# A change to a kernel

A Trainium2 kernel in raw Bass. Each change is traced through the code before it is run; then its result is given, and at the end why.

## The inputs

From the reference program:

~~~python
D_MODEL = 1024
BATCH = 1
SEQ = 256
DEPTH = 2
DEC_BATCH = 8
DEC_SEQ = 8
PAST_LEN = 2048
PAGE_SIZE = 128
HEAD_DIM = 64
ROT_DIM = HEAD_DIM // 4
ROPE_THETA = 500000.0
DIL_PAIRS = ((128, 1), (512, 4), (2048, 16))
N_GROUPS_A = 3
HEADS_PER_GROUP_A = 4
A_OUT = HEADS_PER_GROUP_A * HEAD_DIM
N_HEADS_B = 8
N_KV_B = 2
GQA_B = N_HEADS_B // N_KV_B
WINDOW_B = 128
B_Q = N_HEADS_B * HEAD_DIM
B_KV = N_KV_B * HEAD_DIM
IN_COLS = N_GROUPS_A * 3 * A_OUT + B_Q + 2 * B_KV + 2 * D_MODEL
D_FF = ((8 * D_MODEL // 3 + 127) // 128) * 128
BLK = 128
NORM_EPS = 1e-6
NEG = -1e30
SCALE = HEAD_DIM ** -0.5
kernel_name = "hybrid_dilated_sinkgqa_macaron_decode_step"
_drawn_inputs = setup_inputs
def setup_inputs(seed: int = 0) -> dict:
    key = jax.random.key(seed)
    ks = iter(jax.random.split(key, 24))
    f32 = jnp.float32
    def nrm(shape, scale):
        return jax.random.normal(next(ks), shape, f32) * scale
    def gain(shape):
        return 1.0 + 0.05 * jax.random.normal(next(ks), shape, f32)
    inp = {}
    inp["x_prompt"] = nrm((BATCH, SEQ, D_MODEL), 1.0)
    inp["x_sample"] = nrm((DEC_BATCH, DEC_SEQ, D_MODEL), 1.0)
    inp["cache_a1"] = nrm((DEPTH, DEC_BATCH, min(DIL_PAIRS[0][0], PAST_LEN), 2, HEADS_PER_GROUP_A, HEAD_DIM), 1.0)
    inp["cache_a2"] = nrm((DEPTH, DEC_BATCH, min(DIL_PAIRS[1][0], PAST_LEN), 2, HEADS_PER_GROUP_A, HEAD_DIM), 1.0)
    inp["cache_a3"] = nrm((DEPTH, DEC_BATCH, min(DIL_PAIRS[2][0], PAST_LEN), 2, HEADS_PER_GROUP_A, HEAD_DIM), 1.0)
    inp["cache_b"] = nrm((DEPTH, DEC_BATCH, min(WINDOW_B, PAST_LEN), 2, N_KV_B, HEAD_DIM), 1.0)
    inp["norm_ffn1"] = gain((DEPTH, D_MODEL))
    inp["ffn1_gate"] = nrm((DEPTH, D_MODEL, D_FF), D_MODEL ** -0.5)
    inp["ffn1_up"] = nrm((DEPTH, D_MODEL, D_FF), D_MODEL ** -0.5)
    inp["ffn1_down"] = nrm((DEPTH, D_FF, D_MODEL), D_FF ** -0.5)
    inp["norm_mix"] = gain((DEPTH, D_MODEL))
    inp["w_in"] = nrm((DEPTH, D_MODEL, IN_COLS), D_MODEL ** -0.5)
    inp["sinks"] = nrm((DEPTH, N_HEADS_B), 0.5)
    inp["w_branch_a"] = nrm((DEPTH, A_OUT, D_MODEL), A_OUT ** -0.5)
    inp["w_branch_b"] = nrm((DEPTH, B_Q, D_MODEL), B_Q ** -0.5)
    inp["w_out"] = nrm((DEPTH, D_MODEL, D_MODEL), D_MODEL ** -0.5)
    inp["norm_ffn2"] = gain((DEPTH, D_MODEL))
    inp["ffn2_gate"] = nrm((DEPTH, D_MODEL, D_FF), D_MODEL ** -0.5)
    inp["ffn2_up"] = nrm((DEPTH, D_MODEL, D_FF), D_MODEL ** -0.5)
    inp["ffn2_down"] = nrm((DEPTH, D_FF, D_MODEL), D_FF ** -0.5)
    inp["norm_final"] = gain((D_MODEL,))
    return inp
def setup_inputs(seed=0):
    import zlib
    import numpy as np
    out = dict(_drawn_inputs(seed))
    spreads = {}
    factors = {'sinks': 8.0}
    for name, (base, spread) in spreads.items():
        noise = np.random.default_rng([zlib.crc32(name.encode()), seed]).standard_normal(out[name].shape)
        drawn = base * np.exp(spread * noise) if base else spread * noise
        out[name] = __import__('jax').numpy.asarray(drawn.astype(out[name].dtype))
    for name, factor in factors.items():
        out[name] = (out[name] * factor).astype(out[name].dtype)
    return out
~~~

## The kernel

This version passes the check below. Parts that the changes do not touch are left out, as marked.

~~~python
from contextlib import ExitStack
import numpy as np
import concourse.bass as bass
from concourse import mybir
F32 = mybir.dt.float32
F32R = mybir.dt.float32r
ALU = mybir.AluOpType
ACT = mybir.ActivationFunctionType
P = 128
DEPTH = 2
D = 1024
SEQ = 256
NB, NT = 8, 8
TOK = SEQ + NB * NT
HD = 64
KD = D // P
F = ((8 * D // 3 + 127) // 128) * 128
KF = F // P
DILS = ((128, 1), (512, 4), (2048, 16))
NG = len(DILS)
SCALE = HD ** -0.5
EPS = 1e-6
NEG = -1e30
HALF = 32
CT = 13
WIN = 128
UT = 8
RAW = 4
RING = 4
DN_TILES = (6, 5, 6, 5)
DN_K0 = (0, 6, 11, 17)
BR_TILES = 6
N_IN = 40
U_GU = (0, 132)
U_DN = (44, 176)
U_IN, U_BR, U_WO = 76, 116, 124
NU = 208
START_UNITS = (0, 2, 5, 7)
XPARTS = 4
R_GU, R_DN = (0, 68), (44, 112)
R_BR, R_WO = 52, 60
NR = 120
COLS = [("k", 3, 0), ("v", 3, 0)] + [("q", 3, c) for c in range(4)]
for _g in range(NG):
    COLS += [(_k, _g, _c) for _k in "qkv" for _c in range(2)]
COLS += [(_k, 0, _m) for _m in range(KD) for _k in ("ga", "gb")]
assert len(COLS) == N_IN
KV_UNITS = [u for u, c in enumerate(COLS) if c[0] in "kv"]
K_UNITS = [u for u in KV_UNITS if COLS[u][0] == "k"]
QK_UNITS = [u for u, c in enumerate(COLS) if c[0] in "qk"]
G_UNITS = [u for u, c in enumerate(COLS) if c[0] in ("ga", "gb")]
def qk_slot(kind, g, c):
    if g == 3:
        return 0 if kind == "k" else 1 + c
    return (5 if kind == "q" else 11) + 2 * g + c
def v_slot(g, c):
    return 6 if g == 3 else 2 * g + c
ITEMS = [("B", c, t) for c in range(4) for t in range(2)] + [("SB", h, 0) for h in range(2)]
ITEMS += [("A", h, t) for h in range(2) for t in range(2)] + [("SA", h, 0) for h in range(2)]
ITEMS += [("A", h, t) for h in range(2, 4) for t in range(2)]
NI = len(ITEMS)
SA0 = ITEMS.index(("SA", 0, 0))
NSC = NI - 2
KV_RING = 3
N_KV = 1 + 4 * CT
K_FULL = (0, CT, CT + 1)
N_QM = CT + 2
def mixer_steps():
    steps, unit_at, tile_at = [], [0], [1]
    def unit(with_tile=False):
        u = unit_at[0]
        if u == N_IN:
            return
        unit_at[0] += 1
        steps.append(("U", u))
        if with_tile:
            INNER[u] = tile_at[0]
            tile()
        rows(u - 2)
        if u - 1 in G_UNITS:
            steps.append(("G", u - 1))
    def rows(u):
        if u in KV_UNITS:
            steps.append(("R", u))
    def tile():
        n = tile_at[0]
        if steps[-2:] == [("O", p - 2), ("W", p - 2)] and ("Q", 1) in steps[-4:]:
            return
        if n < N_KV:
            tile_at[0] += 1
            steps.append(("K" if n <= 2 * CT else "V", n))
            if n == CT:
                steps.extend([("E", 1), ("Q", 1)])
            if n == 3 * CT:
                steps.append(("Y", SA0))
    for _ in range(7):
        unit()
    for p in range(NI + 2):
        if p == 10:
            while unit_at[0] < 25:
                unit()
            steps.append(("Q", 0))
        tiles = 10 <= p <= SA0 or p >= SA0 + 2
        if p == SA0 + 1:
            while tile_at[0] <= 2 * CT:
                tile()
        if p < NI:
            steps.append(("S", p))
        if p == 10:
            rows(unit_at[0] - 1)
        if 1 <= p <= NI:
            steps.append(("N", p - 1))
        if tiles and p not in (10, SA0 + 2):
            tile()
        unit(tiles and p not in (10, SA0 + 2))
        if p < 7:
            unit()
        if tiles and p != SA0 + 2:
            tile()
        if 1 <= p <= NI:
            steps.append(("T", p - 1))
        if p == 6:
            steps += [("KB", 0), ("E", 0)]
        if tiles and p not in (10, SA0 + 2):
            tile()
        if 2 <= p:
            steps.append(("O", p - 2))
            if ITEMS[p - 2][0] != "SA":
                steps.append(("W", p - 2))
        if tiles:
            tile()
        if ("Y", SA0) in steps[:-1] and ("X", SA0) not in steps:
            steps += [("X", SA0), ("W", SA0)]
    while tile_at[0] < N_KV:
        tile()
    steps.append(("Y", SA0 + 1))
    unit()
    steps += [("X", SA0 + 1), ("W", SA0 + 1)]
    while unit_at[0] < N_IN:
        unit()
    steps.append(("G", N_IN - 1))
    return steps
INNER = {}
STEPS = mixer_steps()
OUT_ORDER = [n for _k, n in STEPS if _k == "W"]
def cache_load_places():
    at, last = {}, 0
    for kind, n in STEPS:
        if kind == "U":
            last = n
        if kind in ("KB", "K", "V"):
            at[n] = last - (n in INNER.values())
    return [12, 14, 15] + [min(at[n - KV_RING] + 7, 55) for n in range(KV_RING, N_KV)]
KV_PLACE = cache_load_places()
C_COS, C_SIN = 0, TOK
C_MA = 2 * TOK
C_MB = C_MA + NG * SEQ
C_SA = C_MB + SEQ
N_SA = NG * (P + HALF)
C_SB = C_SA + N_SA
N_SB = P + HALF
C_ID = C_SB + N_SB
N_C = C_ID + P
def constants():
    c = np.zeros((P, N_C), np.float32)
    rot = HD // 4
    half = rot // 2
    inv = np.float32(500000.0) ** (-(np.arange(half, dtype=np.float32) * np.float32(2.0) / np.float32(rot)))
    pos = np.concatenate([np.arange(SEQ), np.tile(2048 + np.arange(NT), NB)]).astype(np.float32)
# ... lines 170 to 190 left out
    b = (np.arange(P) // NT % 4)[:, None]
    c[:, C_SB:C_SB + P] = np.where(r > t, 0, NEG)
    c[:, C_SB + P:C_SB + N_SB] = np.where((nb == b) & (s <= t), 0, NEG)
    c[:, C_ID:C_ID + P] = np.eye(P, dtype=np.float32)
    return c
BK_KV = 2
BK_S = 3
BK_T = 5
BK_O = 7
BK_DN = 4
BK_WO = 5
BK_BR = ((0, 1), (3, 4))
def build(nc, a):
    ctx = ExitStack()
    with ctx:
        def sb(name, shape, dt=F32, where=ctx):
            return where.enter_context(nc.sbuf_tensor(name, shape, dt))
        def sem(name):
            return ctx.enter_context(nc.semaphore(name))
# ... lines 210 to 263 left out
        ps = ctx.enter_context(nc.psum_tensor("ps", [P, 8, 512], F32))
# ... lines 265 to 291 left out
        rope_done = sem("rope_done")
# ... lines 293 to 295 left out
        kvt_done = sem("kvt_done")
        kvtok_done = sem("kvtok_done")
# ... lines 298 to 305 left out
        sts_done = sem("sts_done")
# ... lines 307 to 315 left out
        s_pts = sem("s_pts")
        s_new = sem("s_new")
        s_pv = sem("s_pv")
# ... lines 319 to 328 left out
        ident = const[:, C_ID:C_ID + P]
        def at(v):
            return bass.ds(v, 1)
        def plain(eng):
            eng.sem_inc(passed, 1)
        def segments(i):
            kind, _, t = ITEMS[i]
            return {"B": (P * (t + 1), 2), "A": (NG * P * (t + 1), 1), "SB": (N_SB, 2), "SA": (N_SA, 1)}[kind]
        def out_place(i, o):
            kind, h, t = ITEMS[i]
            if kind == "B":
                return o[:, 2 + h, t * P:(t + 1) * P], ps[:, BK_O, 0:P]
            if kind == "A":
                r = slice(HD * (h % 2), HD * (h % 2 + 1))
                return o[r, h // 2, t * P:(t + 1) * P], ps[r, BK_O, 0:P]
            s0 = SEQ + HALF * h
            return o[:, 2:6, s0:s0 + HALF], ps[:, BK_O, 0:P].rearrange("p (c n) -> p c n", c=4)
        def out_halves(half, hh, o):
            r = slice(HD * hh, HD * (hh + 1))
            s0 = SEQ + HALF * half
            src = ps[r, BK_O, 0:2 * (P + 2 * NT)].rearrange("p (c n) -> p c n", c=2)[:, :, 0:P]
            src = src.rearrange("p c (b x) -> p c b x", b=4)[:, :, :, NT * hh:NT * (hh + 1)]
            return o[r, 0:2, s0:s0 + HALF].rearrange("p c (b n) -> p c b n", b=4), src
        def wait_slot_used(eng, L, n):
            m = n - 2
            if m >= 0 and ITEMS[m][0] == "SA":
                eng.wait_ge(s_new, L * 2 + m - SA0 + 1)
            elif m >= 0:
                eng.wait_ge(s_pv, L * NI + OUT_ORDER.index(m) + 1)
        def score_number(n):
            return n if n < SA0 else n - 2
        def kvc_wait(eng, L, n):
            s = n % KV_RING
            per_layer = (N_KV - s + KV_RING - 1) // KV_RING
            eng.wait_ge(kvc_in[s], (L * per_layer + n // KV_RING + 1) * 16)
        def strided(ap, offset, dims):
            return bass.AP(tensor=ap.tensor, offset=ap.offset + offset, ap=[list(ap.ap[0])] + [list(d) for d in dims])
        @block.sync
        def _(sp):
# ... lines 368 to 376 left out
            def load_at(L, base, i, step, s, src, tiles):
                sp.wait_ge(wlo_done, L * NU + i * step + base + s + 1)
                sp.dma_start(raw[:, (base + s) % RAW, 0:tiles * P], src).then_inc(raw_in[(base + s) % RAW], 16)
            def one(ap):
                return ap.rearrange("o p n -> (o p) n")
            def ffn_loads(L, f):
                wg, wu, wd = (a[f"ffn{f + 1}_{k}"] for k in ("gate", "up", "down"))
                def group(i, copy):
                    for s in range(4):
                        w = (wg, wu)[s % 2]
                        load_at(L, U_GU[f], i, 4, s, one(w[at(L * KF + 2 * i + s // 2), :, :]), UT)
                        if copy is not None:
                            rows = slice(s * P // 4, (s + 1) * P // 4)
                            sp.dma_start(one(big_o[at(L), at(copy), f, rows, :].rearrange("l b k n -> (l b) k n")),
                                         one(big[at(L), at(copy), f, rows, :].rearrange("l b k n -> (l b) k n")))\
                                .then_inc(copy_out, 16)
# ... lines 393 to 411 left out
            def store_kv(L, n):
# ... lines 413 to 415 left out
                heads = P * c
                sp.wait_ge(kvtok_done, L * 14 + n + 1)
                if kind == "k":
                    nk = K_UNITS.index(KV_UNITS[n])
# ... lines 420 to 432 left out
                for half in range(2):
                    to = dst[at(L), 4 * half:4 * half + 4, :, kv, heads:heads + P].rearrange("l b t f -> (l b) t f")
                    sp.dma_start(to, new[:, half, :]).then_inc(done, 16)
            def mixer_loads(L):
                w_in, w_br, w_out = a["w_in"], a["w_branch"], a["w_out"]
                for v in range(N_IN + 2 * KD):
                    if v < N_IN:
                        load_at(L, U_IN, 0, 0, v, one(w_in[at(L * N_IN + v), :, :]), UT)
                    elif v < N_IN + KD:
                        load_at(L, U_IN, 0, 0, v, one(w_br[at(L * KD + v - N_IN), :, :]), BR_TILES)
                    else:
                        load_at(L, U_IN, 0, 0, v, one(w_out[at(L * KD + v - N_IN - KD), :, :]), UT)
                    if v == 12:
                        sp.wait_ge(unit_used, L * NU + RING + U_IN)
                        sp.dma_start(vb[:, :, :], vpre_b(L)).then_inc(vb_in, 16)
                    for n in range(N_KV):
                        if KV_PLACE[n] == v:
                            if n == 0:
                                src = a["kcache_b"][at(L), :, :]
# ... lines 452 to 455 left out
                            if n >= KV_RING:
                                sp.wait_ge(kvc_used, L * N_KV + n - KV_RING + 1)
                            sp.dma_start(kvc[:, n % KV_RING, :], one(src)).then_inc(kvc_in[n % KV_RING], 16)
                    for n, u in enumerate(KV_UNITS):
                        if u + 8 == v:
                            store_kv(L, n)
                    if 14 <= v < 22:
# ... lines 463 to 467 left out
                        sp.dma_start(to[at(L), rows, :, :].rearrange("l k b n -> (l k) b n"),
                                     src[at(L), rows, :, :].rearrange("l k b n -> (l k) b n")).then_inc(copy_out, 16)
                sp.wait_ge(v_out, (L + 1) * (7 * 48))
                plain(sp)
# ... lines 472 to 475 left out
            def vpre_b(L):
                return a["vcache_b"][at(L), :, :, :].rearrange("l p b f -> (l p) b f")
# ... lines 478 to 497 left out
        def _(pe):
            def product(out, slot, tile, hi, lo, first, last):
                w0, w1 = (w[:, slot, tile * P:(tile + 1) * P] for w in (whi, wlo))
                pe.matmul(out, w0, hi, start=first, stop=False)
                pe.matmul(out, w0, lo, start=False, stop=False)
                return pe.matmul(out, w1, hi, start=False, stop=last)
            def sum_squares(n):
                pe.wait_ge(ssq_done, (n + 1) * (KD + 1))
                pe.matmul(ps[:, BK_O, 0:TOK], ones[:, :], ssq[:, :], start=True, stop=True).then_inc(ms_ready, 1)
# ... lines 507 to 522 left out
                def gate_up(i, units):
                    for s in units:
                        pe.wait_ge(wlo_done, L * NU + i * 4 + U_GU[f] + s + RAW + 1)
                        pe.wait_ge(taken, L * NR + i * 4 + R_GU[f] + s + 1)
                        for k in range(KD):
                            mm = product(ps[:, s, 0:TOK], s, k, xhi[:, k, :], xlo[:, k, :], k == 0, k == KD - 1)
                        mm.then_inc(unit_used, 1)
                def first_gate_up(s):
                    pe.wait_ge(taken, L * NR + R_GU[f] + s + 1)
                    return ps[:, s, 0:TOK]
                def down(i, first):
                    for o in range(2):
                        pe.wait_ge(taken, L * NR + i * 2 + R_DN[f] + o + RING - 1)
                        for s in range(4):
                            pe.wait_ge(wlo_done, L * NU + i * 8 + U_DN[f] + 4 * o + s + RAW + 1)
                            for n in range(DN_TILES[s]):
                                k = DN_K0[s] + n
                                if first and o == 0:
                                    pe.wait_ge(actlo_done, L * 2 * KF + f * KF + 2 + k + 1)
                                mm = product(ps[:, BK_DN + o, 0:TOK], s, n, act_hi[:, k, :], act_lo[:, k, :],
                                             k == 0, k == KF - 1)
                            mm.then_inc(unit_used, 1)
# ... lines 545 to 551 left out
            def mixer_products(L):
                def scores(i):
                    kind, h, t = ITEMS[i]
                    if i >= 1:
                        pe.wait_ge(s_masked, L * NI + (SA0 if i == SA0 + 2 else i))
                    if kind == "B":
                        if i == 0:
                            pe.wait_ge(rope_done, L * 17 + 5)
                        n = P * (t + 1)
                        for j in range(2):
# ... lines 562 to 564 left out
                    elif kind == "A":
                        pe.wait_ge(rope_done, L * 17 + 17)
                        n = P * (t + 1)
                        r = slice(HD * (h % 2), HD * (h % 2 + 1))
# ... lines 569 to 573 left out
                    else:
                        pe.wait_ge(sts_done, L * 2 + 1)
                        new = slice(SEQ + HALF * h, SEQ + HALF * (h + 1))
                        for j in range(2):
# ... lines 578 to 582 left out
                    mm.then_inc(s_scores, 1)
                def transposes(i):
                    kind, h, t = ITEMS[i]
                    pe.wait_ge(s_norm, L * NI + i + 1)
                    if i >= 1:
                        pe.wait_ge(s_pts, L * NI + i)
                    if i == 6:
                        pe.wait_ge(sts_done, L * 2 + 1)
                    eb = e[:, i % 2, :]
                    if kind in ("A", "B"):
                        for n in range((NG if kind == "A" else 2) * (t + 1)):
                            mm = pe.transpose(ps[:, BK_T + n // 4, n % 4 * P:(n % 4 + 1) * P],
                                              eb[:, n * P:(n + 1) * P], ident)
                    else:
                        for n in range(2 if kind == "SB" else NG):
# ... lines 598 to 602 left out
                def values(i):
                    kind, h, t = ITEMS[i]
                    pe.wait_ge(s_pts, L * NI + i + 1)
                    if kind != "SA" and i >= 1:
                        pe.wait_ge(s_olo, L * NI + OUT_ORDER.index(i))
                    pb, nb = pts[:, i % 2, :], ptn[:, i % 2, :]
                    if kind == "B":
                        pe.wait_ge(kvtok_done, L * 14 + 2)
                        for j in range(2):
                            for kt in range(t + 1):
                                n = j * (t + 1) + kt
                                mm = pe.matmul(ps[HD * j:HD * (j + 1), BK_O, 0:P],
                                               vtok[:, kt, 6 * P + HD * j:6 * P + HD * (j + 1)],
                                               pb[:, n * P:(n + 1) * P], start=kt == 0, stop=kt == t)
                        mm.then_inc(s_pv, 1)
                    elif kind == "A":
                        pe.wait_ge(kvtok_done, L * 14 + 14)
                        for g in range(NG):
                            for kt in range(t + 1):
                                n = g * (t + 1) + kt
                                f0 = v_slot(g, h // 2) * P + HD * (h % 2)
                                mm = pe.matmul(ps[HD * (h % 2):HD * (h % 2 + 1), BK_O, 0:P],
                                               vtok[:, kt, f0:f0 + HD], pb[:, n * P:(n + 1) * P],
                                               start=n == 0, stop=n == NG * (t + 1) - 1)
                        mm.then_inc(s_pv, 1)
                    elif kind == "SB":
                        pe.wait_ge(vb_in, L * 16 + 16)
                        for j in range(2):
                            r = slice(HD * j, HD * (j + 1))
                            pe.matmul(ps[r, BK_O, 0:P], vnew[:, h, 6 * P + HD * j:6 * P + HD * (j + 1)],
                                      nb[:, j * P:(j + 1) * P], start=True, stop=False)
                            for b in range(4):
                                cols = pb[:, j * P:(j + 1) * P].rearrange("p (c n) -> p c n", c=4)[:, :, NT * b:NT * (b + 1)]
                                to = ps[r, BK_O, 0:P].rearrange("p (c n) -> p c n", c=4)[:, :, NT * b:NT * (b + 1)]
                                mm = pe.matmul(to, vb[:, 4 * h + b, r], cols, start=False, stop=b == 3)
                        mm.then_inc(s_pv, 1)
                    else:
                        pe.wait_ge(s_masked, L * NI + SA0 + 2)
                        plain(pe)
                        for g in range(NG):
                            for b in range(4):
                                mm = pe.matmul(ps[HALF * b:HALF * (b + 1), BK_KV, 2 * P * h:2 * P * (h + 1)],
                                               nb[:, g * P + HALF * b:g * P + HALF * (b + 1)],
                                               vnew[:, h, v_slot(g, 0) * P:(v_slot(g, 0) + 2) * P],
                                               start=g == 0 and h == 0, stop=False, skip_group_check=True)
                        mm.then_inc(s_new, 1)
                def cached_keys(n):
                    half, i = divmod(n - 1, CT)
                    g = 0 if i == 0 else 1 if i < 5 else 2
                    def q(b, j, c):
                        return qm[:, b, j, 2 * NT * c:2 * NT * c + HALF]
                    kvc_wait(pe, L, n)
                    if i == 0:
                        pe.wait_ge(qm_done, L * 2 + half + 1)
                        if half == 0:
                            pe.wait_ge(kvtok_done, L * 14 + 14)
                        else:
                            pe.wait_ge(sts_done, L * 2 + 2)
                    new = slice(SEQ + HALF * half, SEQ + HALF * (half + 1))
                    if i == CT - 1:
                        for gn in range(NG):
                            for c in range(2):
                                for b in range(4):
# ... lines 666 to 676 left out
                def cached_values(n):
                    half, i = divmod(n - 1 - 2 * CT, CT)
                    kvc_wait(pe, L, n)
                    if half == 1 and i == 0:
                        pe.wait_ge(osb_done, L * 2 + 1)
                    for b in range(4):
                        mm = pe.matmul(ps[HALF * b:HALF * (b + 1), BK_KV, 2 * P * half:2 * P * (half + 1)],
                                       pm[:, half, b, i, :],
                                       kvc[:, n % KV_RING, 2 * P * b:2 * P * (b + 1)],
                                       start=False, stop=i == CT - 1, skip_group_check=True)
                    mm.then_inc(kvc_used, 1)
                def output_rows(i):
                    pe.wait_ge(osb_done, L * 2 + ITEMS[i][1] + 1)
                    pe.wait_ge(s_olo, L * NI + OUT_ORDER.index(i))
                    for c in range(2):
                        mm = pe.transpose(ps[:, BK_O, c * P:(c + 1) * P], osb[:, c * P:(c + 1) * P], ident)
                    mm.then_inc(s_pv, 1)
                def cached_b():
                    kvc_wait(pe, L, 0)
                    pe.wait_ge(s_pts, L * NI + 6)
                    for j in range(2):
                        r = slice(HD * j, HD * (j + 1))
                        for b in range(NB):
                            to = ps[:, BK_T + j, b // 4 * P:(b // 4 + 1) * P].rearrange("p (c n) -> p c n", c=4)
                            mm = pe.matmul(to[:, :, NT * (b % 4):NT * (b % 4 + 1)], kvc[r, 0, b * P:(b + 1) * P],
                                           qk[r, 1:5, SEQ + NT * b:SEQ + NT * (b + 1)], start=True, stop=True)
                    mm.then_inc(kvc_used, 1)
                def token_rows(u):
                    n = KV_UNITS.index(u)
                    if COLS[u][0] == "k":
                        src = qk[:, qk_slot(*COLS[u]), :]
                        pe.wait_ge(rope_done, L * 17 + QK_UNITS.index(u) + 1)
                    else:
                        src = t1[:, u % 2, :]
                        pe.wait_ge(t1_done, L * N_IN + u + 1)
                    if n >= 1:
                        pe.wait_ge(kvtok_done, L * 14 + n)
                    pe.transpose(ps[:, BK_KV, 0:P], src[:, 0:P], ident)
                    pe.transpose(ps[:, BK_KV, P:2 * P], src[:, P:2 * P], ident)
                    pe.transpose(ps[0:HALF, BK_KV, 2 * P:3 * P], src[:, SEQ:SEQ + HALF], ident)
                    pe.transpose(ps[0:HALF, BK_KV, 3 * P:4 * P], src[:, SEQ + HALF:TOK], ident).then_inc(kvt_done, 1)
                pe.wait_ge(const_in, 32)
                for kind, n in STEPS:
                    if kind == "U" and n == 0:
                        first_units(L, U_IN, L * 3 + 1, lambda s: ps[:, s, 0:TOK])
                    elif kind == "U" and n > 1:
                        pe.wait_ge(wlo_done, L * NU + U_IN + n + RAW + 1)
# ... lines 724 to 745 left out
                for m in range(KD):
                    ba, bb = BK_BR[m % 2]
                    pe.wait_ge(wlo_done, L * NU + U_BR + m + RAW + 1)
                    if m == 0:
                        pe.wait_ge(s_olo, L * NI + NI)
                        pe.wait_ge(zs_done, L * N_IN + N_IN)
                    else:
# ... lines 753 to 757 left out
                def w_out(m, ks):
                    for k in ks:
                        mm = product(ps[:, BK_WO + m % 2, 0:TOK], m % RING, k, mhi[:, k, :], mlo[:, k, :],
                                     k == 0, k == KD - 1)
                    return mm
# ... lines 763 to 783 left out
        def _(act):
            def round_unit(L, base, i, step, s, tiles):
                act.wait_ge(unit_used, L * NU + i * step + base + s + 1)
                act.wait_ge(raw_in[(base + s) % RAW], (L * (NU // RAW) + i * (step // RAW) + (base + s) // RAW + 1) * 16)
                nc.scalar.activation(whi[:, (base + s) % RING, 0:tiles * P], raw[:, (base + s) % RAW, 0:tiles * P],
                                     ACT.Copy).then_inc(whi_done, 1)
            def root(n):
                act.wait_ge(ms_ready, n + 1)
                nc.scalar.activation(rms[:, :], ps[:, BK_O, 0:TOK], ACT.Sqrt, bias=eps[:, :], scale=1.0 / D)\
                    .then_inc(rms_done, 1)
            def round_x(norm, m, slot):
                act.wait_ge(xg_ready, norm * KD + m + 1)
                dst = xhi[:, m, :] if isinstance(m, int) else xhi[:, at(m), :].rearrange("p o n -> p (o n)")
                nc.scalar.activation(dst, xg[:, slot, :], ACT.Copy).then_inc(xhi_done, 1)
            def ffn_act(L, f):
                def gate_up(i, first, tiles):
                    if first:
                        root(L * 3 + 2 * f)
                    for s in range(4):
# ... lines 803 to 807 left out
                        if s % 2 == 1:
                            act.wait_ge(prod_done, L * 2 * KF + i * 2 + f * KF + s // 2 + 1)
                            j = i * 2 + s // 2
                            dst = act_hi[:, j, :] if isinstance(j, int) else \
                                act_hi[:, at(j), :].rearrange("p o n -> p (o n)")
                            nc.scalar.activation(dst, up_s[:, s // 2, :], ACT.Copy).then_inc(acthi_done, 1)
                def down(i, tail):
                    for o in range(2):
                        for s in range(4):
                            round_unit(L, U_DN[f] + 4, i, 8, 4 * o + s,
                                       UT if o == 1 and tail == "next" else DN_TILES[s])
                        round_x(L * 3 + 1 + 2 * f, i * 2 + o, o)
# ... lines 820 to 826 left out
            def mixer_act(L):
                act.wait_ge(const_in, 32)
                for kind, n in STEPS:
                    if kind == "U":
# ... lines 831 to 833 left out
                        if n >= 2:
                            act.wait_ge(t1_done, L * N_IN + n - 1)
                            if n - 2 in QK_UNITS:
                                act.wait_ge(shuf_done, L * 17 + QK_UNITS.index(n - 2) + 1)
                        nc.scalar.activation(zs[:, n % 2, :], ps[:, n % 2, 0:TOK], ACT.Copy).then_inc(zs_done, 1)
                        round_unit(L, U_IN + 4, 0, 0, n, UT if n + 4 < N_IN else BR_TILES)
                    elif kind == "R":
                        g, c = COLS[n][1:]
                        act.wait_ge(kvt_done, L * 14 + KV_UNITS.index(n) + 1)
                        if COLS[n][0] == "k":
                            nk = K_UNITS.index(n)
                            if nk >= 2:
                                tot = (4 * 48, 3 * 48)[nk % 2]
                                act.wait_ge(kst_out[nk % 2], L * tot + 48 * (nk // 2))
                            to, new = kst[:, nk % 2, 0:2 * P], kst[0:HALF, nk % 2, 2 * P:4 * P]
                            nc.scalar.activation(to, ps[:, BK_KV, 0:2 * P], ACT.Copy)
                            nc.scalar.activation(new, ps[0:HALF, BK_KV, 2 * P:4 * P], ACT.Copy)\
                                .then_inc(kvtok_done, 1)
                        else:
                            v0 = v_slot(g, c) * P
                            nc.scalar.activation(vtok[:, :, v0:v0 + P],
                                                 ps[:, BK_KV, 0:2 * P].rearrange("p (t f) -> p t f", t=2), ACT.Copy)
                            nc.scalar.activation(vnew[:, :, v0:v0 + P],
                                                 ps[0:HALF, BK_KV, 2 * P:4 * P].rearrange("p (t f) -> p t f", t=2),
                                                 ACT.Copy).then_inc(kvtok_done, 1)
                    elif kind == "G":
                        k = G_UNITS.index(n)
                        act.wait_ge(t1_done, L * N_IN + n + 1)
                        nc.scalar.activation(gate[:, k, :], t1[:, n % 2, :], ACT.Exp, scale=-1.0).then_inc(gexp_done, 1)
                    elif kind == "S":
                        what, h, t = ITEMS[n]
                        w, segs = segments(n)
                        act.wait_ge(s_masked, L * NI + n + 1)
                        for j in range(segs):
                            mm = nc.scalar.activation(e[:, n % 2, j * w:(j + 1) * w], e[:, n % 2, j * w:(j + 1) * w],
# ... lines 869 to 876 left out
                    elif kind == "T":
                        what, h, t = ITEMS[n]
                        act.wait_ge(s_pt, L * NI + n + 1)
                        wait_slot_used(act, L, n)
                        if what in ("A", "B"):
# ... lines 882 to 887 left out
                        if what == "SA":
# ... lines 889 to 892 left out
                            for g, (offset, dims) in enumerate(by_tile):
# ... lines 894 to 896 left out
                                mm = nc.scalar.activation(
                                    strided(qm_mem[:, :], h * 4 * CT * HALF + offset, dims), part, ACT.Copy)
                            mm.then_inc(s_pts, 1)
                        else:
                            flat = ps[:, BK_T:BK_T + 2, :].rearrange("p b n -> p (b n)")
                            nc.scalar.activation(pts[:, n % 2, 0:w], flat[:, 0:w], ACT.Copy).then_inc(s_pts, 1)
                    elif kind == "E":
                        if n == 0:
                            act.wait_ge(kvc_used, L * N_KV + 1)
                            nc.scalar.activation(stb[:, :, :], ps[:, BK_T:BK_T + 2, 0:2 * P], ACT.Copy)\
                                .then_inc(sts_done, 1)
                        else:
                            act.wait_ge(kvc_used, L * N_KV + 1 + CT)
                            act.wait_ge(s_scores, L * NSC + 10)
                            nc.scalar.activation(sts[:, 0:N_SA], ps[:, BK_KV, 0:N_SA], ACT.Copy)\
                                .then_inc(sts_done, 1)
                    elif kind == "Y":
                        act.wait_ge(kvc_used, L * N_KV + 1 + (3 + ITEMS[n][1]) * CT)
                        if ITEMS[n][1] == 1:
                            act.wait_ge(s_pv, L * NI + OUT_ORDER.index(SA0) + 1)
# ... lines 917 to 946 left out
        def _(dve):
            def rest_unit(L, base, i, step, s, tiles):
                dve.wait_ge(whi_done, L * NU + i * step + base + s + 1)
                nc.vector.tensor_tensor(wlo[:, (base + s) % RING, 0:tiles * P], raw[:, (base + s) % RAW, 0:tiles * P],
                                        whi[:, (base + s) % RING, 0:tiles * P].bitcast(F32), ALU.subtract)\
                    .then_inc(wlo_done, 1)
            def chunk(t, m):
                return t[:, m, :] if isinstance(m, int) else t[:, at(m), :].rearrange("p o n -> p (o n)")
            def gain(norm, m):
                if isinstance(norm, int) and isinstance(m, int):
                    return gains[:, norm, m:m + 1]
                g = gains[:, :, :].rearrange("p n k -> p (n k)")
                return g[:, at(norm * KD + m)]
            def scale_x(norm, m, slot):
                nc.vector.tensor_scalar(xg[:, slot, :], chunk(x, m), gain(norm, m), None, ALU.mult)\
                    .then_inc(xg_ready, 1)
            def rest_x(norm, m, slot):
                dve.wait_ge(xhi_done, norm * KD + m + 1)
                nc.vector.tensor_tensor(chunk(xlo, m), xg[:, slot, :], chunk(xhi, m).bitcast(F32), ALU.subtract)\
                    .then_inc(xs_ready, 1)
            def invert(n):
                dve.wait_ge(rms_done, n + 1)
                nc.vector.reciprocal(rinv[:, :], rms[:, :]).then_inc(rinv_ready, 1)
                dve.wait_ge(rinv_ready, n + 1)
            def add_to_x(L, bank, m, result, factor):
                nc.vector.scalar_tensor_tensor(chunk(x, m), ps[:, bank, 0:TOK], factor, chunk(x, m),
                                               ALU.mult, ALU.add).then_inc(taken, 1)
                dve.wait_ge(taken, L * NR + result + RING + 1)
            def ffn_vec(L, f):
                def gate_up(i, first, tiles):
                    if first:
                        invert(L * 3 + 2 * f)
                    for s in range(4):
                        dve.wait_ge(unit_used, L * NU + i * 4 + U_GU[f] + s + RING + 1)
                        if s % 2 == 0:
                            dve.wait_ge(actlo_done, L * 2 * KF + i * 2 + f * KF + s // 2 + 1)
                        nc.vector.tensor_tensor((gate_s, up_s)[s % 2][:, s // 2, :], ps[:, s, 0:TOK], rinv[:, :],
                                                ALU.mult).then_inc(taken, 1)
                        rest_unit(L, U_GU[f] + 4, i, 4, s, tiles[s])
                def down(i, tail):
                    norm = L * 3 + 1 + 2 * f
                    for o in range(2):
                        for s in range(4):
                            if s == 3:
                                dve.wait_ge(unit_used, L * NU + i * 8 + U_DN[f] + 4 * o + s + RING + 1)
                                add_to_x(L, BK_DN + o, i * 2 + o, i * 2 + R_DN[f] + o, 0.5)
                                scale_x(norm, i * 2 + o, o)
                            rest_unit(L, U_DN[f] + 4, i, 8, 4 * o + s,
                                      UT if o == 1 and tail == "next" else DN_TILES[s])
                        rest_x(norm, i * 2 + o, o)
# ... lines 997 to 1003 left out
            def mixer_vec(L):
                dve.wait_ge(const_in, 32)
                shuffle = [p + 8 if p < 8 else p - 8 if p < 16 else p for p in range(32)]
                for kind, n in STEPS:
                    b = n % 2
                    if kind == "U":
# ... lines 1010 to 1015 left out
                        if n in QK_UNITS:
                            k = QK_UNITS.index(n)
                            dve.wait_ge(zs_done, L * N_IN + n + 1)
                            if k >= 1:
                                dve.wait_ge(rope_done, L * 17 + k)
                            plain(dve)
                            nc.vector.stream_shuffle(sh[:, :], zs[:, b, :], shuffle).then_inc(shuf_done, 1)
# ... lines 1023 to 1028 left out
                            nc.vector.tensor_tensor(qk[:, qk_slot(*COLS[n]), :], t1[:, b, :], sh[:, :], ALU.add)\
                                .then_inc(rope_done, 1)
                        rest_unit(L, U_IN + 4, 0, 0, n, UT if n + 4 < N_IN else BR_TILES)
                    elif kind == "Q":
                        dve.wait_ge(qm_zero, L + 1)
                        if n == 0:
                            dve.wait_ge(rope_done, L * 17 + 17)
                        else:
                            dve.wait_ge(kvc_used, L * N_KV + 1 + CT)
                        new = slice(SEQ + HALF * n, SEQ + HALF * (n + 1))
                        step_b, step_j = N_QM * 6 * NT, 6 * NT
                        for c in range(2):
                            for hh in range(2):
# ... lines 1042 to 1061 left out
                    elif kind == "S":
# ... lines 1063 to 1066 left out
                        elif h == 0:
                            dve.wait_ge(sts_done, L * 2 + 2)
                        else:
                            dve.wait_ge(kvc_used, L * N_KV + 1 + 2 * CT)
                        if n >= 2:
                            dve.wait_ge(s_pt, L * NI + n - 1)
                        plain(dve)
                        flat = ps[:, BK_S:BK_S + 2, :].rearrange("p b n -> p (b n)")
# ... lines 1075 to 1091 left out
                        mm.then_inc(s_max, 1)
                        dve.wait_ge(s_max, L * NI + n + 1)
                        nc.vector.tensor_scalar(nmx[:, b, 0:segs], mx[:, b, 0:segs], -SCALE, None, ALU.mult)\
                            .then_inc(s_masked, 1)
# ... lines 1096 to 1168 left out
            def chunk(t, m):
                return t[:, m, :] if isinstance(m, int) else t[:, at(m), :].rearrange("p o n -> p (o n)")
            def clear_squares(norm, first=False):
                if not first:
                    pool.wait_ge(rinv_ready, norm)
                    plain(pool)
                nc.gpsimd.memset(ssq[:, :], 0.0).then_inc(ssq_done, 1)
            def add_squares(norm, m):
                pool.wait_ge(ssq_done, norm * (KD + 1) + m + 1)
                nc.gpsimd.tensor_tensor(sq[:, :], chunk(x, m), chunk(x, m), ALU.mult).then_inc(sq_done, 1)
                pool.wait_ge(sq_done, norm * KD + m + 1)
                nc.gpsimd.tensor_tensor(ssq[:, :], ssq[:, :], sq[:, :], ALU.add).then_inc(ssq_done, 1)
# ... lines 1181 to 1241 left out
def tiles_of(w, order=None):
    l, k, n = w.shape
    w = w.reshape(l, k // P, P, n // P, P).transpose(0, 3, 2, 1, 4).reshape(l, n // P, P, k)
    return np.ascontiguousarray(w if order is None else w[:, order]).reshape(-1, P, k)
def gqa_columns(w, axis):
    shape = list(w.shape)
    split = shape[:axis] + [2, 4, HD] + shape[axis + 1:]
    return w.reshape(split).swapaxes(axis, axis + 1).reshape(shape)
# ... lines 1250 to 1256 left out
    rows = np.repeat(s.reshape(DEPTH, 2, 4), HALF, axis=2)
# ... lines 1258 to 1276 left out
    tiles = [i["cache_a1"]] + [i["cache_a2"][:, :, r::4] for r in range(4)] + [i["cache_a3"][:, :, r::16] for r in range(8)]
    kv = np.stack(tiles, axis=2).reshape(DEPTH, NB, CT, P, 2, 2, P)
    kv = kv.reshape(DEPTH, 2, 4, CT, P, 2, 2, P)
# ... lines 1280 to 1287 left out
_OUTS = {"y": (P, KD, TOK)}
# ... lines 1289 to 1291 left out
def kernel(**inputs):
# ... lines 1293 to 1296 left out
    aps = {n: nc.dram_tensor(f"in_{n}", v.shape, mybir.dt.from_np(v.dtype), kind="ExternalInput").ap() for n, v in arrays.items()}
    for n, shape in _OUTS.items():
        aps[n] = nc.dram_tensor(f"out_{n}", shape, F32, kind="ExternalOutput").ap()
# ... lines 1300 to 1305 left out
~~~

## The check

Each version is built for the chip and then run in the instruction-level simulator with its race detector on. The run must end, and the outputs must be finite and agree with the reference within bounds. A version can fail by a data race, a semaphore race, a deadlock, NaN or inf, wrong values, a read of memory that it has not written, or a refusal by the build. The simulator fills memory that was never written with NaN and refuses most reads of bytes that still belong to an earlier tile. The race detector takes semaphore waits and drains, with what follows from them, as order. Queue order serves between TensorE's matmuls and transposes, except in the row-tile case below; on another engine it does not order a compute instruction's write after an earlier compute instruction's read, whatever the distance. It also counts as data races, when nothing orders them, two engines on one PSUM bank and 32-partition quadrant, reads included; two matmuls from different row tiles of one tiling mode into one bank and quadrant; and two Pool instructions in which different Q7 cores both read or both write the same 16 partitions, the cores being counted from each operand's start partition. A wait on an engine's compute instruction covers its earlier compute instructions. Most reads of SBUF or PSUM bytes last written under another tensor's name are refused, padding included.

## Change 1, to the kernel above

~~~diff
--- before.py
+++ after.py
@@ -41,8 +41,8 @@
 R_BR, R_WO = 52, 60
 NR = 120
 COLS = [("k", 3, 0), ("v", 3, 0)] + [("q", 3, c) for c in range(4)]
-for _g in range(NG):
-    COLS += [(_k, _g, _c) for _k in "qkv" for _c in range(2)]
+COLS += [("q", _g, _c) for _g in range(NG) for _c in range(2)]
+COLS += [(_k, _g, _c) for _g in range(NG) for _k in "kv" for _c in range(2)]
 COLS += [(_k, 0, _m) for _m in range(KD) for _k in ("ga", "gb")]
 assert len(COLS) == N_IN
 KV_UNITS = [u for u, c in enumerate(COLS) if c[0] in "kv"]
@@ -55,9 +55,10 @@
     return (5 if kind == "q" else 11) + 2 * g + c
 def v_slot(g, c):
     return 6 if g == 3 else 2 * g + c
+A_FIRST = 3
 ITEMS = [("B", c, t) for c in range(4) for t in range(2)] + [("SB", h, 0) for h in range(2)]
-ITEMS += [("A", h, t) for h in range(2) for t in range(2)] + [("SA", h, 0) for h in range(2)]
-ITEMS += [("A", h, t) for h in range(2, 4) for t in range(2)]
+_A = [("A", h, t) for h in range(4) for t in range(2)]
+ITEMS += _A[:A_FIRST] + [("SA", h, 0) for h in range(2)] + _A[A_FIRST:]
 NI = len(ITEMS)
 SA0 = ITEMS.index(("SA", 0, 0))
 NSC = NI - 2
@@ -73,7 +74,7 @@
             return
         unit_at[0] += 1
         steps.append(("U", u))
-        if with_tile:
+        if with_tile and tile_at[0] < N_KV:
             INNER[u] = tile_at[0]
             tile()
         rows(u - 2)
@@ -84,50 +85,49 @@
             steps.append(("R", u))
     def tile():
         n = tile_at[0]
-        if steps[-2:] == [("O", p - 2), ("W", p - 2)] and ("Q", 1) in steps[-4:]:
+        if n == N_KV or n == CT + 1 and ("Q", 1) in steps[-5:]:
             return
-        if n < N_KV:
-            tile_at[0] += 1
-            steps.append(("K" if n <= 2 * CT else "V", n))
-            if n == CT:
-                steps.extend([("E", 1), ("Q", 1)])
-            if n == 3 * CT:
-                steps.append(("Y", SA0))
+        tile_at[0] += 1
+        steps.append(("K" if n <= 2 * CT else "V", n))
+        if n == CT:
+            steps.extend([("E", 1), ("Q", 1)])
+        if n == 3 * CT:
+            steps.append(("Y", SA0))
     for _ in range(7):
         unit()
     for p in range(NI + 2):
-        if p == 10:
-            while unit_at[0] < 25:
-                unit()
+        if p == 3:
             steps.append(("Q", 0))
-        tiles = 10 <= p <= SA0 or p >= SA0 + 2
         if p == SA0 + 1:
             while tile_at[0] <= 2 * CT:
                 tile()
+        places = TILE_PLACES[BEAT_TILES[p]]
         if p < NI:
             steps.append(("S", p))
-        if p == 10:
-            rows(unit_at[0] - 1)
         if 1 <= p <= NI:
             steps.append(("N", p - 1))
-        if tiles and p not in (10, SA0 + 2):
+        if "a" in places:
             tile()
-        unit(tiles and p not in (10, SA0 + 2))
+        unit("b" in places)
+        if "c" in places:
+            tile()
         if p < 7:
-            unit()
-        if tiles and p != SA0 + 2:
-            tile()
+            unit("d" in places)
+        if p == 9:
+            while unit_at[0] < 25:
+                unit()
+            rows(23)
         if 1 <= p <= NI:
             steps.append(("T", p - 1))
-        if p == 6:
+        if p == 1:
             steps += [("KB", 0), ("E", 0)]
-        if tiles and p not in (10, SA0 + 2):
+        if "e" in places:
             tile()
         if 2 <= p:
             steps.append(("O", p - 2))
             if ITEMS[p - 2][0] != "SA":
                 steps.append(("W", p - 2))
-        if tiles:
+        if "f" in places:
             tile()
         if ("Y", SA0) in steps[:-1] and ("X", SA0) not in steps:
             steps += [("X", SA0), ("W", SA0)]
@@ -140,9 +140,13 @@
         unit()
     steps.append(("G", N_IN - 1))
     return steps
+BEAT_TILES = [0] * 3 + [1, 2, 2, 2, 2, 2, 1] + [4, 5, 4, 3, 0] + [1, 4, 4, 4, 4, 4, 4]
+TILE_PLACES = {0: "", 1: "f", 2: "ce", 3: "cef", 4: "bcef", 5: "abcef"}
 INNER = {}
 STEPS = mixer_steps()
 OUT_ORDER = [n for _k, n in STEPS if _k == "W"]
+def before(kind, step):
+    return sum(k == kind for k, _ in STEPS[:STEPS.index(step)])
 def cache_load_places():
     at, last = {}, 0
     for kind, n in STEPS:
@@ -150,7 +154,7 @@
             last = n
         if kind in ("KB", "K", "V"):
             at[n] = last - (n in INNER.values())
-    return [12, 14, 15] + [min(at[n - KV_RING] + 7, 55) for n in range(KV_RING, N_KV)]
+    return [8, 9, 10] + [min(at[n - KV_RING] + 7, 55) for n in range(KV_RING, N_KV)]
 KV_PLACE = cache_load_places()
 C_COS, C_SIN = 0, TOK
 C_MA = 2 * TOK
@@ -194,6 +198,7 @@
     c[:, C_ID:C_ID + P] = np.eye(P, dtype=np.float32)
     return c
 BK_KV = 2
+BK_ROWS = 6
 BK_S = 3
 BK_T = 5
 BK_O = 7
@@ -442,7 +447,7 @@
                         load_at(L, U_IN, 0, 0, v, one(w_br[at(L * KD + v - N_IN), :, :]), BR_TILES)
                     else:
                         load_at(L, U_IN, 0, 0, v, one(w_out[at(L * KD + v - N_IN - KD), :, :]), UT)
-                    if v == 12:
+                    if v == 8:
                         sp.wait_ge(unit_used, L * NU + RING + U_IN)
                         sp.dma_start(vb[:, :, :], vpre_b(L)).then_inc(vb_in, 16)
                     for n in range(N_KV):
@@ -586,8 +591,10 @@
                     pe.wait_ge(s_norm, L * NI + i + 1)
                     if i >= 1:
                         pe.wait_ge(s_pts, L * NI + i)
-                    if i == 6:
+                    if before("KB", ("T", i)) and not (i and before("KB", ("T", i - 1))):
                         pe.wait_ge(sts_done, L * 2 + 1)
+                    if kind != "B":
+                        pe.wait_ge(kvtok_done, L * 14 + before("R", ("T", i)))
                     eb = e[:, i % 2, :]
                     if kind in ("A", "B"):
                         for n in range((NG if kind == "A" else 2) * (t + 1)):
@@ -638,6 +645,7 @@
                         mm.then_inc(s_pv, 1)
                     else:
                         pe.wait_ge(s_masked, L * NI + SA0 + 2)
+                        pe.wait_ge(kvtok_done, L * 14 + 14)
                         plain(pe)
                         for g in range(NG):
                             for b in range(4):
@@ -654,9 +662,10 @@
                     kvc_wait(pe, L, n)
                     if i == 0:
                         pe.wait_ge(qm_done, L * 2 + half + 1)
-                        if half == 0:
-                            pe.wait_ge(kvtok_done, L * 14 + 14)
-                        else:
+                    if i == CT - 1 and half == 0:
+                        pe.wait_ge(rope_done, L * 17 + 17)
+                    if i == 0:
+                        if half == 1:
                             pe.wait_ge(sts_done, L * 2 + 2)
                     new = slice(SEQ + HALF * half, SEQ + HALF * (half + 1))
                     if i == CT - 1:
@@ -693,7 +702,8 @@
                     mm.then_inc(s_pv, 1)
                 def cached_b():
                     kvc_wait(pe, L, 0)
-                    pe.wait_ge(s_pts, L * NI + 6)
+                    pe.wait_ge(s_pts, L * NI + before("T", ("KB", 0)))
+                    pe.wait_ge(kvtok_done, L * 14 + before("R", ("KB", 0)))
                     for j in range(2):
                         r = slice(HD * j, HD * (j + 1))
                         for b in range(NB):
@@ -711,10 +721,14 @@
                         pe.wait_ge(t1_done, L * N_IN + u + 1)
                     if n >= 1:
                         pe.wait_ge(kvtok_done, L * 14 + n)
-                    pe.transpose(ps[:, BK_KV, 0:P], src[:, 0:P], ident)
-                    pe.transpose(ps[:, BK_KV, P:2 * P], src[:, P:2 * P], ident)
-                    pe.transpose(ps[0:HALF, BK_KV, 2 * P:3 * P], src[:, SEQ:SEQ + HALF], ident)
-                    pe.transpose(ps[0:HALF, BK_KV, 3 * P:4 * P], src[:, SEQ + HALF:TOK], ident).then_inc(kvt_done, 1)
+                    if before("KB", ("R", u)):
+                        pe.wait_ge(sts_done, L * 2 + 1)
+                    if before("T", ("R", u)) > ITEMS.index(("SB", 0, 0)):
+                        pe.wait_ge(s_pts, L * NI + before("T", ("R", u)))
+                    pe.transpose(ps[:, BK_ROWS, 0:P], src[:, 0:P], ident)
+                    pe.transpose(ps[:, BK_ROWS, P:2 * P], src[:, P:2 * P], ident)
+                    pe.transpose(ps[0:HALF, BK_ROWS, 2 * P:3 * P], src[:, SEQ:SEQ + HALF], ident)
+                    pe.transpose(ps[0:HALF, BK_ROWS, 3 * P:4 * P], src[:, SEQ + HALF:TOK], ident).then_inc(kvt_done, 1)
                 pe.wait_ge(const_in, 32)
                 for kind, n in STEPS:
                     if kind == "U" and n == 0:
@@ -846,15 +860,15 @@
                                 tot = (4 * 48, 3 * 48)[nk % 2]
                                 act.wait_ge(kst_out[nk % 2], L * tot + 48 * (nk // 2))
                             to, new = kst[:, nk % 2, 0:2 * P], kst[0:HALF, nk % 2, 2 * P:4 * P]
-                            nc.scalar.activation(to, ps[:, BK_KV, 0:2 * P], ACT.Copy)
-                            nc.scalar.activation(new, ps[0:HALF, BK_KV, 2 * P:4 * P], ACT.Copy)\
+                            nc.scalar.activation(to, ps[:, BK_ROWS, 0:2 * P], ACT.Copy)
+                            nc.scalar.activation(new, ps[0:HALF, BK_ROWS, 2 * P:4 * P], ACT.Copy)\
                                 .then_inc(kvtok_done, 1)
                         else:
                             v0 = v_slot(g, c) * P
                             nc.scalar.activation(vtok[:, :, v0:v0 + P],
-                                                 ps[:, BK_KV, 0:2 * P].rearrange("p (t f) -> p t f", t=2), ACT.Copy)
+                                                 ps[:, BK_ROWS, 0:2 * P].rearrange("p (t f) -> p t f", t=2), ACT.Copy)
                             nc.scalar.activation(vnew[:, :, v0:v0 + P],
-                                                 ps[0:HALF, BK_KV, 2 * P:4 * P].rearrange("p (t f) -> p t f", t=2),
+                                                 ps[0:HALF, BK_ROWS, 2 * P:4 * P].rearrange("p (t f) -> p t f", t=2),
                                                  ACT.Copy).then_inc(kvtok_done, 1)
                     elif kind == "G":
                         k = G_UNITS.index(n)
@@ -1032,7 +1046,7 @@
                     elif kind == "Q":
                         dve.wait_ge(qm_zero, L + 1)
                         if n == 0:
-                            dve.wait_ge(rope_done, L * 17 + 17)
+                            dve.wait_ge(rope_done, L * 17 + 11)
                         else:
                             dve.wait_ge(kvc_used, L * N_KV + 1 + CT)
                         new = slice(SEQ + HALF * n, SEQ + HALF * (n + 1))
~~~

### Trace

1. Hunks in order.
   - `COLS`: all queries now come before the group keys and values.
   - `A_FIRST = 3`: SA moves to items 13 and 14.
   - `unit`/`tile`: guards on `N_KV` and on `("Q", 1)`.
   - Beats: `BEAT_TILES`/`TILE_PLACES`; Q0 at p=3, KB/E0 at p=1, the unit catch-up at p=9.
   - `before` is new; `KV_PLACE` starts 8, 9, 10; the `vb` load moves to v=8.
   - `BK_ROWS = 6`: token rows leave bank 2, in PE writes and ACT reads.
   - PE waits: `sts_done` and `kvtok_done` in transposes, SA values, `cached_keys`, `cached_b` and `token_rows`.
   - DVE: Q0 waits `rope_done` 11 instead of 17.

2. Units. `COLS` is 0 k3, 1 v3, 2–5 q3, 6–11 group queries, then k,k,v,v per group in 12–23, and gates from 24. That makes 40, so the assert holds. `QK_UNITS` = 0, 2–11, 12, 13, 16, 17, 20, 21, which is 17. `KV_UNITS` = 0, 1, 12–23, which is 14. Whether the host column order follows `COLS` sits in left-out lines.

3. Items: B 0–7, SB 8–9, A 10–12, SA 13–14, A 15–19. NI=20, SA0=13, NSC=18. `BEAT_TILES` has 3+7+5+7=22=NI+2 entries. It is defined before `STEPS = mixer_steps()` runs.

4. Schedule by hand. Seven units come first (0–6), then two per beat: p=2 ends with U12, p=3 with U14, p=6 with U20, p=7 U21, p=8 U22. Beat 9 emits U23, then U24, whose `rows(u - 2)` is R22, then `rows(23)`. Beats 10–21 emit U25–U36, and the tail 37–39. Rows come out as R0, R1, R12…R23, in `KV_UNITS` order, as the counts demand.

5. Tiles. p=3 gives K1; p=4–8 give K2–K11; p=9 gives K12; p=10 place "b" gives K13, E1, Q1 inside U25. Could `INNER` record a tile that `tile()` then declines? After Q1, places c, e and f of p=10 all see `("Q", 1)` in `steps[-5:]` and return, but none of them is an inner place. At p=11 "a" the last five are T9, O8, W8, S11, N10, so K14 goes out before the inner unit; `INNER[26]` = 15 is then real. p=11 ends at 18, p=12 at 22, p=13 at 25, p=14 adds K26. V27 is at p=15; V28–V31 at p=16; V39 at p=18 "f", then Y13; V40 is inside p=19's unit; V52 is in the tail. No mismatch.

6. Bank 2. Rows no longer touch it. K1–K13 fill it, E1 reads it after `kvc_used` 14, K14 waits `sts_done` 2. S14 reads half 1 after `kvc_used` 27, and O13 waits `s_masked` 15. O13 (p=15) precedes V27. O13's `start=g == 0 and h == 0` clears the bits of the whole bank in each 32-partition quadrant, as the Trainium skill's PSUM page states. V27–V30 write only columns 0–255, so O14's columns 256–511 are still clear and its first product overwrites. K1's own start flags are left out; K14 follows K13 in the same bank and faces set bits too, so the half-1 case already needs a start of its own.

7. Bank 6 shared by rows, KB and transposes: who can meet whom?
   - B transposes use `BK_T + n // 4` with at most four tiles, so bank 5 only.
   - KB (p=1, after T0) waits `s_pts` 1 and `kvtok_done` 2; exactly R0 and R1 precede it.
   - E0 copies banks 5–6. T1 is the single transpose whose condition holds: `before("KB", T1)`=1, `before("KB", T0)`=0. It waits `sts_done`.
   - R12 (p=3) onward waits `sts_done` as well.
   - T8 (p=9) comes after R23 and waits `kvtok_done` 14. Every R has `before("T")` ≤ 8, so the `s_pts` branch is never taken and none is needed.
   - T11 and later A tiles with t=1 use bank 6 under the chain of `s_pts` waits.
   
   A wait on ACT's second copy also covers its first. KB's row tiles j=0 and j=1 go to separate banks. All accesses are ordered.

8. Layer 1's R0 against layer 0's `w_out` in bank 6: `add_to_x` reads that bank and increments `taken`, on which the later FFN products wait. Closed.

9. Q0 with `rope_done` 11: U11, the eleventh rope, is at p=2, before Q0 on the same DVE queue, and the semaphore wait covers it. Group queries are units 6–11. K13 needs the new keys: it now waits `rope_done` 17 itself, and U21 has passed on DVE. K2–K12 need only cache and `qm`.

10. Removed `kvtok_done` 14 in `cached_keys`: what depended on it? SA values read `vnew`, and that branch gains `kvtok_done` 14. A values keep theirs. SB values read v3 after PE's earlier wait for 2.

11. Does `qm_zero` arrive by p=3? Its Pool side is in left-out `mixer_pool`. If the memset sat behind a later normalisation step, DVE would block at Q0. No printed line shows that, and none excludes it.

12. Loads. sp at v=8 waits `wlo_done` for unit 4, which DVE makes in U0's step, and then `unit_used` up to all FFN units; that wait precedes `vb` and cache loads 0, 1, 2 at v=8, 9, 10 on the same queue. KB uses slot 0 at U10. For n≥3 the place is `at[n-3]+7`: K1 has at=14, so load 4 is at v=21, reached after DVE ends U13, waiting `kvc_used` 2. It holds back load 22, needed in step U18, while K1 follows U14. Middle: K10 has at=22, so load 13 is at 29, reached after U21; K13 is in U25. Late: V32 is inside U32, at=31, so load 35 is at 38, reached after U30. No cycle.

13. `kst` reuse: R16 (nk=3) waits for the store of unit 12 at v=20. Cache waits up to v=20 concern tiles with at ≤ 13, here only KB, and R16 follows U18. R20 waits for v=24, at ≤ 17; R20 follows U22. R21 waits for v=25, at ≤ 18, and follows U23. Free of cycles.

14. SA moved by one. Slots swap to 1 and 0, consistently through `i % 2`. Item 15's scores wait `s_masked` 13, after item 12, the last user of banks 3–4. `wait_slot_used` for 15 and 16 gives `s_new` 1 and 2. W order is 0–12, 15, 16, 17, 13, 18, 19, 14, matching the `s_pv` increments. E1's `s_scores` 10 is met, since S10 precedes it on PE. V40 waits `osb_done` 1 from Y13, which ACT reaches at p=18 after V39.

15. Weighing. No printed line yields a fault. The riskiest new access is the rows' use of bank 6 beside KB and E0; it is closed by `pe.wait_ge(sts_done, L * 2 + 1)` under `before("KB", ("R", u))` and by T8's `kvtok_done` wait. What remains is the unseen Pool zeroing before an earlier Q0, whose failure would be a deadlock. A pass is forecast.

Verdict before the run: it passes the check (chance of passing: 70 in 100).

### Result

The version failed with a data race.

~~~text
PsumBankConflict: PSUM bank conflict (core 0): PE WRITE(ps) and the earlier Activation READ(ps) both use PSUM bank 6, partitions 0-31, and nothing orders them: the earlier instruction is Activation instruction #277 and engine PE is only synchronized with Activation instructions through #276.
Prior Instruction I-6992 : ACT Activation wait:S[s_pv]>=R[Activation_tmp_6802] out=[dt.float32@ptn_set:[[768, 32], [1, 256]]] in=[dt.float32@ps_set+3072:[[4096, 32], [1, 256]], 0, 1, 0] func=ActivationFunctionType.Copy 
Current Instruction I-3854 :  PE Matmult wait:S[sts_done]>=R[PE_tmp_3017] out=[dt.float32@ps_set+3072:[[4096, 128], [1, 128]]] in=[dt.float32@const_set+2304:[[2432, 128], [1, 128]], dt.float32@t1_set+320:[[640, 128], [1, 128]]] start_tensor_calc=True stop_tensor_calc=True is_transpose=True tile_size=(128, 128) tile_position=(0, 0) 
~~~

## Trying a fix

The Activation read is T8's copy of 256 columns into `ptn` slot 0, item 8 being SB. The PE write is a value unit's row transpose from odd `t1`, from bank 6 column 0. Step 4's row order is wrong: at p=9 `rows(23)` emits R23 ahead of T8, and at p=10 U25's own `rows(u - 2)` emits R23 again. `before` uses `STEPS.index`, so it sees only the first R23, gives 8, and the second omits its `s_pts` wait. The second also makes 15 `kvtok_done` increments where every count assumes 14. The repair needs one R23. Dropping the added `rows(23)` leaves U25's; `before` then gives 9 and selects the wait on T8's copies. Filtering duplicates in `rows` would work too, but leave that branch dead. No other printed call repeats a row.

~~~diff
--- before.py
+++ after.py
@@ -117,5 +117,4 @@
             while unit_at[0] < 25:
                 unit()
-            rows(23)
         if 1 <= p <= NI:
             steps.append(("T", p - 1))
~~~

R23 now follows K13 in U25 and waits `s_pts` 9; T8 waits `kvtok_done` 13 and T9 waits 14, so bank 6 is ordered and the count returns to 14. K14 stays in p=10's last place, where the failing version had it, and K26 still falls in p=13. Reaching T8 shows that layer 0 passed Q0. Left-out `t1` waits and later SA or layer-1 accesses remain risks, but a pass is likelier. Chance of passing: 80 in 100.

The patched version passed the check.

The run confirms that a single R23, behind T8, passes in the simulator; it was not run on a chip. It does not test the `s_pts` branch alone, nor show whether the surplus `kvtok_done` increment would have failed by itself. The patch cures the fault: the extra emission is gone, and the one left waits `s_pts` 9. It gives up R23's place at p=9, so R23 now waits for T8's copies.

## Why change 1 failed

The rule is that accesses of two engines to one PSUM bank and quadrant, reads included, need an order; here they are a TensorE write and a ScalarE read. Before the change rows used bank 2 and this copy bank 6, and `rows(unit_at[0] - 1)` was `rows(24)`, a gate, so R23 came once, from U25. A chip is exposed too: the Trainium skill's PSUM page says that such accesses collide and that the hardware does not arbitrate.

The trace in hindsight. Step 4 failed. It wrote that U24 has `rows(u - 2)` as R22, "then `rows(23)`", then "Beats 10–21 emit U25–U36", without applying `rows(u - 2)` to U25. Its list R0, R1, R12…R23 "as the counts demand" was fitted to 14 instead of counted: the printed steps gave 15.

Step 5 inherited this: with R23 after Q1, place f of p=10 sees R23, G24, T9, O8, W8 as the last five steps, so it does not return and K14 goes out there. `INNER[26]` is then 16, beats 11 to 13 end at tiles 19, 23 and 26, and p=14 adds none. That holds in the patched version as well.

Step 7 inherited it too. "Every R has `before("T")` ≤ 8" held for the index of the first R23, not for the second emission, and T8's `kvtok_done` wait does not protect T8 from a row step issued after it. In the patched version R23 has 9 and takes the branch that the step called unused. Step 15 wrongly said that no printed line yields a fault. It named the rows' use of bank 6 only beside KB and E0, and counted T8's `kvtok_done` wait among what closes it.

Comparing the removed `rows(unit_at[0] - 1)` with the added literal `rows(23)` would have exposed the duplicate before the run. The doubt over Pool zeroing in steps 11 and 15 was not what failed, and the patched version passed with Q0 still at p=3.

To carry over. When a generated schedule gains an explicit step, list every emission of it, before and after the insertion point, and check that the usual emitter does not issue it as well. A helper using `STEPS.index` sees only the first copy.
